# A change to a kernel

A Trainium2 kernel in Tile for eight cores. Each change is traced through the code before it is run; then its result is given, and at the end why.

## The inputs

From the reference program:

~~~python
D_MODEL = 1024
BATCH = 1
SEQ = 1024
DEPTH = 1
CTX_LEN = 256
GRID_W = 64
A_CHUNK = 2 * GRID_W
A_WIDTH = D_MODEL
A_GROUPS = 8
A_GROUP_DIM = A_WIDTH // A_GROUPS
GLA_HEADS = 4
GLA_DK = D_MODEL // 2
GLA_DV = D_MODEL
GLA_HEAD_K = GLA_DK // GLA_HEADS
GLA_HEAD_V = GLA_DV // GLA_HEADS
GLA_GATE_RANK = 16
GLA_TAU = 16.0
GLA_CHUNK = 64
N_EXPERTS = 16
N_EXPERT_GROUPS = 4
EXPERTS_PER_GROUP = N_EXPERTS // N_EXPERT_GROUPS
TOP_K = 2
D_EXPERT = 3 * D_MODEL // 2
MOE_BLOCK = 128
EPS = 1e-6
IN_SIZES = (2 * A_WIDTH, GLA_DK, GLA_DK, GLA_DV, GLA_DV, GLA_GATE_RANK, GLA_GATE_RANK, 2 * D_MODEL)
IN_COLS = sum(IN_SIZES)
kernel_name = "hybrid_gmlp_gla_moe_diffusion_block"
_drawn_inputs = setup_float32
def setup_float32(seed: int = 0) -> dict:
    key = jax.random.key(0)
    ks = iter(jax.random.split(key, 32))
    nrm = lambda shape, std: jax.random.normal(next(ks), shape, jnp.float32) * std
    L = DEPTH
    return {
        "x": nrm((BATCH, SEQ, D_MODEL), 1.0),
        "c": nrm((BATCH, D_MODEL), 1.0),
        "ctx": nrm((BATCH, CTX_LEN, D_MODEL), 1.0),
        "c_ctx": nrm((D_MODEL,), 1.0),
        "w_mod": nrm((L, D_MODEL, 6 * D_MODEL), 0.5 * D_MODEL ** -0.5),
        "b_mod": nrm((L, 6 * D_MODEL), 0.01),
        "g_norm1": 1.0 + nrm((L, D_MODEL), 0.01),
        "g_norm2": 1.0 + nrm((L, D_MODEL), 0.01),
        "w_in": nrm((L, D_MODEL, IN_COLS), D_MODEL ** -0.5),
        "w_gate2": nrm((L, 2, GLA_GATE_RANK, GLA_DK), GLA_GATE_RANK ** -0.5),
        "b_gate2": nrm((L, 2, GLA_DK), 0.1),
        "gla_norm_g": 1.0 + nrm((L, GLA_DV), 0.01),
        "sgu_ln_g": 1.0 + nrm((L, A_WIDTH), 0.01),
        "sgu_ln_b": nrm((L, A_WIDTH), 0.01),
        "sgu_w": nrm((L, A_GROUPS, A_CHUNK, A_CHUNK), A_CHUNK ** -0.5),
        "sgu_b": 1.0 + nrm((L, A_GROUPS, A_CHUNK), 0.01),
        "w_branch_a": nrm((L, A_WIDTH, D_MODEL), A_WIDTH ** -0.5),
        "w_branch_b": nrm((L, GLA_DV, D_MODEL), GLA_DV ** -0.5),
        "b_branch": nrm((L, 2 * D_MODEL), 0.01),
        "w_out": nrm((L, D_MODEL, D_MODEL), D_MODEL ** -0.5),
        "w_router": nrm((D_MODEL, N_EXPERTS), D_MODEL ** -0.5),
        "b_router": nrm((N_EXPERTS,), 0.01),
        "w_exp_gate": nrm((L, N_EXPERTS, D_MODEL, D_EXPERT), D_MODEL ** -0.5),
        "w_exp_up": nrm((L, N_EXPERTS, D_MODEL, D_EXPERT), D_MODEL ** -0.5),
        "w_exp_down": nrm((L, N_EXPERTS, D_EXPERT, D_MODEL), D_EXPERT ** -0.5),
        "g_final": 1.0 + nrm((D_MODEL,), 0.01),
    }
def setup_float32(seed=0):
    import zlib
    import numpy as np
    out = dict(_drawn_inputs(seed))
    spreads = {}
    factors = {'ctx': 3.81,
     'c_ctx': 5.384,
     'g_norm1': 5.775,
     'g_norm2': 18.203,
     'b_gate2': 4.632,
     'gla_norm_g': 99.708,
     'sgu_ln_g': 94.17,
     'sgu_ln_b': 92.332,
     'sgu_b': 64.0,
     'b_branch': 28.855,
     'b_router': 33.769,
     'g_final': 168.021}
    for name, (base, spread) in spreads.items():
        noise = np.random.default_rng([zlib.crc32(name.encode()), seed]).standard_normal(out[name].shape)
        drawn = base * np.exp(spread * noise) if base else spread * noise
        out[name] = __import__('jax').numpy.asarray(drawn.astype(out[name].dtype))
    for name, factor in factors.items():
        out[name] = (out[name] * factor).astype(out[name].dtype)
    return out
def setup_inputs():
    return {k: jnp.asarray(v).astype(jnp.bfloat16) for k, v in setup_float32(0).items()}
~~~

## The kernel

This version passes the check below. Parts that the changes do not touch are left out, as marked.

~~~python
import math
from concourse import mybir
import concourse.bass as bass
from concourse.kernels.custom_comms.mesh import (
    tile_mesh_allgather_device,
    tile_mesh_alltoall_device,
)
BF = mybir.dt.bfloat16
F32 = mybir.dt.float32
I32 = mybir.dt.int32
U32 = mybir.dt.uint32
ALU = mybir.AluOpType
ACTF = mybir.ActivationFunctionType
AXL = mybir.AxisListType
AX = ("core_a", "core_b", "hbm")
RG = [list(range(8))]
EPS = 1e-6
CAP = 192
OV = 64
K = 1024
def input_shard_spec():
    return {
        "x": (None, AX, None),
        "ctx": (None, AX, None),
        "gla_norm_g": (None, AX),
        "w_exp_gate": (None, AX, None, None),
        "w_exp_up": (None, AX, None, None),
        "w_exp_down": (None, AX, None, None),
    }
def kernel(tc, ins, outs):
    nc = tc.nc
    V, S, G, T, SY = nc.vector, nc.scalar, nc.gpsimd, nc.tensor, nc.sync
# ... lines 33 to 35 left out
    dp = tc.tile_pool(name="dram", bufs=1, space=bass.MemoryType.DRAM)
    with sp as sp, bp as bp, pp as pp, dp as dp:
        cnt = [0]
        def small(shape, dt=F32, name=None):
            cnt[0] += 1
            return sp.tile(shape, dt, name=name or f"sm{cnt[0]}")
        def big(shape, dt, off, name):
            return bp.tile(shape, dt, offset=int(off * K), name=name)
        def ps(shape, dt=F32):
            cnt[0] += 1
            return pp.tile(shape, dt, name=f"ps{cnt[0]}", tag="ps")
        def rsqrt(out, src, eps=EPS, steps=3):
            shp = [src.shape[0], src.shape[1]]
            v, t = small(shp), small(shp)
            V.tensor_scalar(v[:], src, eps, None, op0=ALU.add)
            yi = out.bitcast(I32)
            V.tensor_scalar(yi, v[:].bitcast(I32), 1, None, op0=ALU.logical_shift_right)
            V.tensor_scalar(yi, yi, -1.0, float(0x5F3759DF), op0=ALU.mult, op1=ALU.add)
            V.tensor_scalar(v[:], v[:], -0.5, None, op0=ALU.mult)
            for _ in range(steps):
                V.tensor_tensor(t[:], out, out, op=ALU.mult)
                V.tensor_tensor(t[:], t[:], v[:], op=ALU.mult)
                V.scalar_tensor_tensor(out, t[:], 1.5, out, op0=ALU.add, op1=ALU.mult)
        def ag(out, in_, stream=None):
            tile_mesh_allgather_device(tc, out, in_, "R p f -> S p R f", replica_groups=RG, stream=stream)
        def split(hi, lo, src):
            S.copy(hi, src)
            V.tensor_tensor(lo, src, hi, op=ALU.subtract)
        def acc(out, pairs, first=True, last=True):
            n = len(pairs)
            for i, (l, r) in enumerate(pairs):
                T.matmul(out, lhsT=l, rhs=r, start=(first and i == 0), stop=(last and i == n - 1))
        order_sp = tc.manual_schedule(engines={mybir.EngineType.SP})
        order_sp.__enter__()
        pid = SY.partition_id()
        hd = pid // 2
        cvec = small([128, 2, 8], BF)
        SY.dma_start(out=cvec[:, 0], in_=ins["c"][0].rearrange("(p k) -> p k", k=8))
        SY.dma_start(out=cvec[:, 1], in_=ins["c_ctx"].rearrange("(p k) -> p k", k=8))
        rows = small([64, 128], BF)
        SY.dma_start(out=rows[24:30], in_=ins["b_mod"][0].rearrange("(s q) -> s q", q=1024)[:, bass.ds(pid * 128, 128)])
        S.dma_start(out=rows[0:8], in_=ins["g_norm1"][0].rearrange("(r p) -> r p", p=128))
        wmod = big([128, 6, 8, 128], BF, 118, "wmod")
        wm = ins["w_mod"][0].rearrange("(p k) f -> p k f", k=8)
        xt = big([128, 1024], BF, 130, "xt")
        ct = big([32, 1024], BF, 132, "ct")
        for m in (1, 0):
            SY.dma_start(out=wmod[:, m], in_=wm[:, :, bass.ds(pid * 128 + 1024 * m, 128)])
        S.dma_start(out=xt[:], in_=ins["x"][0])
        S.dma_start(out=ct[:], in_=ins["ctx"][0])
        S.dma_start(out=rows[8:16], in_=ins["g_norm2"][0].rearrange("(r p) -> r p", p=128))
        S.dma_start(out=rows[16:24], in_=ins["g_final"].rearrange("(r p) -> r p", p=128))
        S.dma_start(out=rows[32:33], in_=ins["gla_norm_g"][0].rearrange("(r p) -> r p", p=128))
        SY.dma_start(out=rows[30:31], in_=ins["b_branch"][:, bass.ds(pid * 128, 128)])
        SY.dma_start(out=rows[31:32], in_=ins["b_branch"][:, bass.ds(pid * 128 + 1024, 128)])
        SY.dma_start(out=rows[33:35], in_=ins["b_gate2"][0, :, bass.ds(hd * 128, 128)])
        wi = ins["w_in"][0].rearrange("(k p) f -> p k f", p=128)
        wlr = small([128, 8, 32], BF, "wlr")
        SY.dma_start(out=wlr[:], in_=wi[:, :, 5120:5152])
        winK = big([128, 8, 128], BF, 166, "winK")
        winVV = big([128, 2, 8, 128], BF, 168, "winVV")
# ... lines 97 to 99 left out
        def wcols(dst, c0):
            SY.dma_start(out=dst, in_=wi[:, :, bass.ds(c0, 128)])
        wcols(winK[:], hd * 128 + 2560)
        wcols(winVV[:, 0], pid * 128 + 3072)
        def load_mod2():
            for m in range(2, 6):
                SY.dma_start(out=wmod[:, m], in_=wm[:, :, bass.ds(pid * 128 + 1024 * m, 128)])
        wg2 = small([64, 2, 128], BF)
        V.memset(wg2[:], 0.0)
        for d in range(2):
            for a in range(2):
                SY.dma_start(out=wg2[32 * a + 16 * d : 32 * a + 16 * d + 16, d], in_=ins["w_gate2"][0, d, :, bass.ds(hd * 128, 128)])
        ones = small([128, 128], BF, "ones")
        G.memset(ones[:], 1.0)
        ident = small([128, 128], BF, "ident")
        G.affine_select(out=ident[:], in_=ones[:], pattern=[[1, 128]], compare_op=ALU.is_equal, fill=0.0, base=0, channel_multiplier=-1)
# ... lines 116 to 120 left out
        G.affine_select(out=mask[:, 0], in_=ones[:], pattern=[[1, 128]], compare_op=ALU.is_ge, fill=0.0, base=0, channel_multiplier=-1)
        G.memset(mask[0:64, 0, 64:128], 0.0)
        G.affine_select(out=mask[:, 1], in_=ones[:], pattern=[[-1, 128]], compare_op=ALU.is_ge, fill=0.0, base=0, channel_multiplier=1)
        G.memset(mask[64:128, 1, 0:64], 0.0)
        tri = small([128, 128], BF, "tri")
        G.affine_select(out=tri[:], in_=ones[:], pattern=[[1, 128]], compare_op=ALU.is_ge, fill=0.0, base=-1, channel_multiplier=-1)
# ... lines 127 to 166 left out
        def modpart(m0, m1):
            n = m1 - m0
            pm = ps([128, n, 4])
            for m in range(m0, m1):
                for k in range(8):
                    T.matmul(pm[:, m - m0], lhsT=wmod[:, m, k], rhs=sc[:, k], start=(k == 0), stop=(k == 7))
            mine = small([128, n, 2], F32)
            V.tensor_tensor(mine[:], pm[:, :, 0:2], vec[:, 24 + m0 : 24 + m1].unsqueeze(2).broadcast_to([128, n, 2]), op=ALU.add)
            V.tensor_tensor(mine[:], mine[:], pm[:, :, 2:4], op=ALU.add)
            mv_ = small([128, 8, n, 2], F32)
            ag(mv_[:].rearrange("p r a b -> p r (a b)"), mine[:].rearrange("p a b -> p (a b)"))
            return mv_
        mod1 = modpart(0, 2)
        xT = small([128, 8, 128], BF, "xT")
# ... lines 181 to 183 left out
        own = ((xt, 128, 0), (ct, 32, 1))
        for (src, n, col) in own:
            S.activation(junk[:n], src[:], ACTF.Square, accum_out=ss[:n, col : col + 1])
        V.tensor_scalar(ss[:], ss[:], 1.0 / 1024, None, op0=ALU.mult)
        rr = small([128, 2])
        rsqrt(rr[:], ss[:])
        xr = []
        for (src, n, col) in own:
            dg = big([n, 128], F32, 138 + 0.5 * col, f"dg{col}")
            V.tensor_scalar(dg[:], ident_f[:n], rr[:n, col : col + 1], None, op0=ALU.mult)
            pt = ps([128, 8, n], BF)
            for k in range(8):
                T.transpose(pt[:, k], src[:, k * 128 : (k + 1) * 128], ident[:n, :n])
            xsb = xT if col == 0 else big([128, 8, n], BF, 139, "xTc")
            S.copy(xsb[:], pt[:])
            prb = ps([128, n])
            T.matmul(prb[:], lhsT=ones_f[:n], rhs=dg[:, :n], start=True, stop=True)
            xr_ = big([128, 8, n], F32, 142 + 4 * col, f"xr{col}")
            V.tensor_tensor(xr_[:], xsb[:], prb[:].unsqueeze(1).broadcast_to([128, 8, n]), op=ALU.mult)
            xr.append(xr_)
        A = small([128, 8, 2])
        V.scalar_tensor_tensor(
            A[:], mod1[:, :, 1], 1.0, vec[:, 0:8].unsqueeze(2).broadcast_to([128, 8, 2]), op0=ALU.add, op1=ALU.mult
        )
        hsx = big([128, 2, 8, 128], BF, 176, "hsx")
        hsc = big([128, 8, 2, 32], BF, 172, "hsc")
        h32 = big([128, 8, 128], F32, 147, "h32")
        c32 = big([128, 8, 32], F32, 151, "c32")
        hx_hi = big([128, 8, 8, 128], BF, 0, "hx_hi")
        hx_lo = big([128, 8, 8, 128], BF, 16, "hx_lo")
        hcx = big([128, 8, 8, 2, 32], BF, 32, "hcx")
        hT = [hx_hi, hx_lo]
        V.tensor_tensor(c32[:], xr[1][:], A[:, :, 1:2].broadcast_to([128, 8, 32]), op=ALU.mult)
        V.tensor_tensor(c32[:], c32[:], mod1[:, :, 0, 1:2].broadcast_to([128, 8, 32]), op=ALU.add)
        V.tensor_copy(hsc[:, :, 0], c32[:])
        V.tensor_tensor(hsc[:, :, 1], c32[:], hsc[:, :, 0], op=ALU.subtract)
        ag(hcx[:].rearrange("p r k a t -> p r (k a t)"), hsc[:].rearrange("p k a t -> p (k a t)"), stream="c")
        for k in range(8):
            if k < 6:
                S.activation(hsx[:, 0, k], xr[0][:, k], ACTF.Identity, scale=A[:, k, 0:1], bias=mod1[:, k, 0, 0:1])
            else:
                V.tensor_scalar(hsx[:, 0, k], xr[0][:, k], A[:, k, 0:1], mod1[:, k, 0, 0:1], op0=ALU.mult, op1=ALU.add)
        ag(hx_hi[:].rearrange("p r k t -> p r (k t)"), hsx[:, 0].rearrange("p k t -> p (k t)"), stream="b")
        for k in range(8):
            V.tensor_scalar(h32[:, k], xr[0][:, k], A[:, k, 0:1], mod1[:, k, 0, 0:1], op0=ALU.mult, op1=ALU.add)
        V.tensor_tensor(hsx[:, 1], h32[:], hsx[:, 0], op=ALU.subtract)
        KA = [(k, a) for k in range(8) for a in range(2)]
        plr = ps([32, 160])
        acc(plr[:, 0:128], [(wlr[:, k], hsx[:, a, k]) for k, a in KA])
        acc(plr[:, 128:160], [(wlr[:, k], hsc[:, k, a]) for k, a in KA])
        lro = small([64, 160], BF, "lro")
        V.tensor_copy(lro[0:32], plr[:])
        V.tensor_tensor(lro[32:64], plr[:], lro[0:32], op=ALU.subtract)
        lrA = big([64, 8, 160], BF, 158, "lrA")
        ag(lrA[:], lro[:], stream="d")
        ag(hx_lo[:].rearrange("p r k t -> p r (k t)"), hsx[:, 1].rearrange("p k t -> p (k t)"), stream="b")
        C_U, C_R, C_GB, C_GA = winU, winB2[:, 0], winB2[:, 1], winB2[:, 2]
        wcols(winQ[:], hd * 128 + 2048)
# ... lines 242 to 245 left out
        load_mod2()
        def wload(nm, off):
            w = big([128, 8, 1024], BF, off, nm)
            for j in range(4):
                SY.dma_start(
                    out=w[:, 2 * j : 2 * j + 2],
                    in_=ins[nm][0].rearrange("(k p) f -> p k f", p=128)[:, 2 * j : 2 * j + 2],
                )
            return w
        def eload(nm_, e, off):
            n = 12 if nm_ == "w_exp_down" else 8
            w = big([128, n, 12288 // n], BF, off, f"{nm_}{e}")
            src = ins[nm_][0, e].rearrange("(k p) f -> p k f", p=128)
            for j in range(0, n, 2):
                SY.dma_start(out=w[:, j : j + 2], in_=src[:, j : j + 2])
            return w
        sgw = big([128, 8, 128], BF, 102, "sgw")
        SY.dma_start(out=sgw[:], in_=ins["sgu_w"][0].rearrange("g t s -> t g s"))
        wab = [wload("w_branch_a", 142)]
        sgb = small([1, 8, 128], BF, "sgb")
        SY.dma_start(out=sgb[:], in_=ins["sgu_b"][0:1])
        lng = big([128, 1024], BF, 114, "lng")
        SY.dma_start(out=lng[:], in_=ins["sgu_ln_g"].broadcast_to([128, 1024]))
        lnb = big([128, 1024], BF, 116, "lnb")
        SY.dma_start(out=lnb[:], in_=ins["sgu_ln_b"].broadcast_to([128, 1024]))
        wr = small([128, 8, 16], BF, "wr")
        SY.dma_start(out=wr[:], in_=ins["w_router"].rearrange("(k p) e -> p k e", p=128))
        br = small([1, 16], BF, "br")
        SY.dma_start(out=br[:], in_=ins["b_router"].rearrange("(a e) -> a e", a=1))
        gate0 = eload("w_exp_gate", 0, 118)
        qT = big([128, 1024], F32, 60, "qT")
        kT = big([128, 1280], F32, 64, "kT")
        v = big([128, 10, 128], F32, 69, "v")
        sndA = big([128, 8, 256], F32, 40, "sndA")
        sndB = big([128, 8, 384], F32, 48, "sndB")
        hTc = big([128, 8, 2, 8, 32], BF, 182, "hTc")
        def half(a, h, k):
            return hT[a][:, 4 * h : 4 * h + 4, k]
        for a2 in range(2):
            V.tensor_copy(hTc[:, :, a2].rearrange("p k r t -> p r k t"), hcx[:, :, :, a2])
        pkc = ps([128, 256])
        acc(pkc[:], [(winK[:, k], hTc[:, k, a2].rearrange("p r t -> p (r t)")) for k, a2 in KA])
        S.copy(kT[:, 0:256], pkc[:])
        for j in range(2):
            p = ps([128, 128])
            acc(p[:], [(hTc[:, k, a, 4 * j : 4 * j + 4].rearrange("p r t -> p (r t)"), winVV[:, 0, k]) for k, a in KA])
            S.copy(v[:, j], p[:])
        pkq = [ps([128, 512]) for _ in range(4)]
        for a in range(2):
            for i, p in enumerate(pkq):
                pass
                acc(p[:], [((winK, winQ)[i // 2][:, k], half(a, i % 2, k)) for k in range(8)], first=(a == 0), last=(a == 1))
        for i, p in enumerate(pkq):
            if i < 2:
                S.copy(kT[:, 256 + 512 * i : 768 + 512 * i], p[:])
            else:
                V.tensor_copy(qT[:, 512 * (i - 2) : 512 * (i - 2) + 512], p[:])
        qb = small([128, 1], F32, "qb")
# ... lines 304 to 306 left out
        for d in range(2):
            bg = vec[:, 33 + d : 34 + d]
            for j, (t0, n) in enumerate(((0, 256), (256, 512), (768, 512))):
                p = ps([128, 512])
                rhs = lrA[:, :, 128:160] if j == 0 else lrA[:, 4 * j - 4 : 4 * j, 0:128]
                T.matmul(p[:, :n], lhsT=wg2[:, d], rhs=rhs, start=True, stop=True)
                S.activation(a0[:, d, t0 : t0 + n], p[:, :n], ACTF.Abs, bias=bg)
                V.tensor_scalar(zm[:, d, t0 : t0 + n], p[:, :n], bg, 0.0, op0=ALU.add, op1=ALU.min)
        S.activation(a0[:], a0[:], ACTF.Exp, scale=-1.0)
        for d in range(2):
            S.activation(a0[:, d], a0[:, d], ACTF.Ln, bias=1.0)
        b = big([128, 2, 1280], F32, 74, "b")
        for d in range(2):
            V.tensor_tensor(zm[:, d], zm[:, d], a0[:, d], op=ALU.subtract)
            if d == 0:
                V.tensor_tensor_scan(b[:, d], rmask[:], zm[:, d], 0.0, op0=ALU.mult, op1=ALU.add)
            else:
                V.tensor_tensor_scan(b[:, d, ::-1], rmask[:], zm[:, d, ::-1], 0.0, op0=ALU.mult, op1=ALU.add)
        dl = small([128, 2, 20], F32, "dl")
        qi = big([128, 2, 1024], F32, 94, "qi")
        ki = big([128, 2, 1280], F32, 102, "ki")
        ks = big([128, 2, 1280], F32, 84, "ks")
        for d in range(2):
            last = 63 if d == 0 else 0
            S.activation(dl[:, d], b[:, d].rearrange("p (n c) -> p n c", c=64)[:, :, last], ACTF.Exp, scale=1.0 / 16)
            S.activation(ki[:, d], b[:, d], ACTF.Exp, scale=-1.0 / 16)
            S.activation(qi[:, d], b[:, d, 256:], ACTF.Exp, scale=1.0 / 16, bias=qb[:])
            V.tensor_tensor(ki[:, d], kT[:], ki[:, d], op=ALU.mult)
            V.tensor_tensor(qi[:, d], qT[:], qi[:, d], op=ALU.mult)
            G.tensor_tensor(
                ks[:, d].rearrange("p (n c) -> p n c", c=64),
                ki[:, d].rearrange("p (n c) -> p n c", c=64),
                dl[:, d].unsqueeze(2).broadcast_to([128, 20, 64]),
                op=ALU.mult,
            )
        for r in range(8):
            p = ps([128, 256])
            acc(p[:], [(hT[a][:, r, k], winVV[:, :, k]) for k, a in KA])
            V.tensor_copy(v[:, 2 + r], p[:, 0:128])
            S.copy(sndA[:, r, 0:128], p[:, 128:256])
        S.activation(sndA[:, :, 0:128], sndA[:, :, 0:128], ACTF.Gelu_apprx_tanh)
        def cproj(c0, h):
            p = ps([128, 512])
            acc(p[:], [(c0[:, k], half(a, h, k)) for k, a in KA])
            return p
        hb = small([128, 3], F32, "hb")
        V.tensor_scalar(hb[:], vec[:, 30:33], 0.5, None, op0=ALU.mult)
        def gate(gi, c0, h):
            p = cproj(c0, h)
            S.activation(
                sndB[:, 4 * h : 4 * h + 4, 128 * gi : 128 + 128 * gi],
                p[:].rearrange("p (r t) -> p r t", t=128),
                ACTF.Tanh,
                scale=0.5,
                bias=hb[:, gi : gi + 1],
            )
        def rproj(h):
            p = cproj(C_R, h)
            tr = big([128, 512], F32, 32 + 2 * h, f"tr{h}")
            S.activation(tr[:], p[:], ACTF.Tanh, scale=0.5)
            V.scalar_tensor_tensor(tr[:], tr[:], 1.0, p[:], op0=ALU.add, op1=ALU.mult)
            V.tensor_scalar(
                sndB[:, 4 * h : 4 * h + 4, 256:384], tr[:].rearrange("p (r t) -> p r t", t=128), hb[:, 2:3], None, op0=ALU.mult
            )
        mod2 = modpart(2, 6)
        def md(seg, k):
            return mod2[:, k, seg - 2, 0:1]
        wrf = small([128, 8, 16], F32)
        V.tensor_copy(wrf[:], wr[:])
# ... lines 376 to 384 left out
        for h in range(2):
            p = cproj(C_U, h)
            S.activation(sndA[:, 4 * h : 4 * h + 4, 128:256], p[:].rearrange("p (r t) -> p r t", t=128), ACTF.Gelu_apprx_tanh)
        rcvA = big([128, 8, 256], F32, 158, "rcvA")
        tile_mesh_alltoall_device(tc, rcvA[:], sndA[:], replica_groups=RG, stream="b")
        pw = ps([128, 8, 128], BF)
        for g in range(8):
            T.transpose(pw[:, g], sgw[:, g], ident[:])
        sgT = big([128, 8, 128], BF, 112, "sgT")
        S.copy(sgT[:], pw[:])
        ksT = big([128, 2, 10, 128], F32, 74, "ksT")
        for d in range(2):
            for (j0, n) in ((0, 4), (4, 4), (8, 2)):
                p = ps([128, 4, 128])
                for i in range(n):
                    T.transpose(p[:, i], ks[:, d, 128 * (j0 + i) : 128 * (j0 + i) + 128], ident_f[:])
                S.copy(ksT[:, d, j0 : j0 + n], p[:, :n])
        att = big([128, 2, 8, 128], F32, 60, "att")
        for d in range(2):
            for j in range(2):
# ... lines 405 to 412 left out
        def state(d, i):
            return st[d][:, i - 1] if i < 4 else Sb[d][:, order[d][i] - 4]
        def steps(g):
            for d in range(2):
                kvp = [ps([128, 2, 128]) for _ in range(2)]
                todo = range(4 * g, min(4 * g + 4, 19))
                for i in todo:
                    c = order[d][i]
                    pr = slice(64 * (c % 2), 64 * (c % 2) + 64)
                    T.matmul(kvp[c % 2][:, i % 4 // 2], lhsT=ksT[pr, d, c // 2], rhs=v[pr, c // 2], start=True, stop=True)
                for i in todo:
                    c = order[d][i]
                    kv = kvp[c % 2][:, i % 4 // 2]
                    if i == 0:
                        V.tensor_copy(state(d, 1), kv)
                    else:
                        V.scalar_tensor_tensor(state(d, i + 1), state(d, i), dl[:, d, c : c + 1], kv, op0=ALU.mult, op1=ALU.add)
        steps(0)
# ... lines 431 to 437 left out
        steps(4)
        gate(0, C_GA, 0)
        vgt = rcvA[:, :, 0:128]
        bst = small([128, 2, 6])
# ... lines 442 to 456 left out
        for j in range(2):
            p = ps([128, 4, 128])
            for i in range(4):
                r = 4 * j + i
                T.matmul(p[:, i], lhsT=v[:, 2 + r], rhs=att[:, 0, r], start=True, stop=False)
                for d in range(2):
                    for hh in range(2):
                        c = 2 * r + hh
                        T.matmul(
                            p[:, i, 64 * hh : 64 * hh + 64],
                            lhsT=Sb[d][:, c],
                            rhs=qi[:, d, 64 * c : 64 * c + 64],
                            start=False,
                            stop=False,
                            skip_group_check=True,
                        )
                T.matmul(p[:, i], lhsT=v[:, 2 + r], rhs=att[:, 1, r], start=False, stop=True)
            S.copy(osnd[:, 4 * j : 4 * j + 4], p[:])
        orc = big([128, 8, 128], F32, 78, "orc")
        tile_mesh_alltoall_device(tc, orc[:], osnd[:], replica_groups=RG, stream="c")
        AT = big([128, 2, 8, 128], BF, 36, "AT")
        for j in range(2):
            jj = slice(4 * j, 4 * j + 4)
            p = ps([128, 4, 128])
            for i in range(4):
                g = 4 * j + i
                acc(p[:, i], [(vnh[:, 0, g], sgT[:, g]), (vnh[:, 1, g], sgT[:, g]), (ones[0:1, :], sgb[:, g])])
            u = rcvA[:, jj, 128:256]
            V.tensor_tensor(u, p[:], u, op=ALU.mult)
            split(AT[:, 0, jj], AT[:, 1, jj], u)
        gate(0, C_GA, 1)
        rcvB = big([128, 8, 384], F32, 0, "rcvB")
        tile_mesh_alltoall_device(tc, rcvB[:], sndB[:], replica_groups=RG, stream="b")
        GA_, GB_, SR_ = slice(0, 128), slice(128, 256), slice(256, 384)
        wab.append(wload("w_branch_b", 44))
        wab.append(wload("w_out", 20))
        down0 = eload("w_exp_down", 0, 166)
        osq = big([128, 8, 128], F32, 64, "osq")
        S.activation(osq[:], orc[:], ACTF.Square)
        po = ps([128, 4])
        for h in range(4):
            acc(po[:, h : h + 1], [(osq[:, 2 * h + j], o256[:]) for j in range(2)])
        ro = small([128, 4])
        rsqrt(ro[:], po[:])
        dgo = big([128, 4, 128], F32, 72, "dgo")
        for h in range(4):
            V.tensor_scalar(dgo[:, h], ident_f[:], ro[:, h : h + 1], None, op0=ALU.mult)
        def lin(w, src, j):
            p = ps([128, 4, 128])
            for i in range(4):
                d = 4 * j + i
                acc(p[:, i], [(w[:, k, 128 * d : 128 * d + 128], src[:, a, k]) for k, a in KA])
            return p
        gat = big([128, 8, 128], F32, 60, "gat")
        ya = [lin(wab[0], AT, 0)]
        prb = ps([128, 4, 128])
        T.matmul(prb[:], lhsT=ones_f[:], rhs=dgo[:], start=True, stop=True)
        ya.append(lin(wab[0], AT, 1))
        BT32 = big([128, 8, 128], F32, 68, "BT32")
        V.tensor_tensor(BT32[:], orc[:], rcvB[:, :, SR_], op=ALU.mult)
        for j in range(2):
            V.tensor_tensor(BT32[:, j::2], BT32[:, j::2], prb[:], op=ALU.mult)
        BT = big([128, 2, 8, 128], BF, 82, "BT")
        split(BT[:, 0], BT[:, 1], BT32[:])
        for j in range(2):
            jj = slice(4 * j, 4 * j + 4)
            V.scalar_tensor_tensor(gat[:, jj], rcvB[:, jj, GA_], 1.0, ya[j][:], op0=ALU.add, op1=ALU.mult)
        warm = small([128, 2])
        S.activation(warm[:, 0:1], gat[:, 7, 0:1], ACTF.Exp, scale=0.0)
        yb = [lin(wab[1], BT, j) for j in range(2)]
        up0 = eload("w_exp_up", 0, 142)
        down1 = eload("w_exp_down", 1, 48)
        GT32 = big([128, 8, 128], F32, 86, "GT32")
        GT = big([128, 2, 8, 128], BF, 90, "GT")
        for j in range(2):
            jj = slice(4 * j, 4 * j + 4)
            V.scalar_tensor_tensor(GT32[:, jj], rcvB[:, jj, GB_], 1.0, yb[j][:], op0=ALU.add, op1=ALU.mult)
            V.tensor_tensor(GT32[:, jj], gat[:, jj], GT32[:, jj], op=ALU.add)
            split(GT[:, 0, jj], GT[:, 1, jj], GT32[:, jj])
        g1h = small([128, 8])
        V.tensor_scalar(g1h[:], mod2[:, :, 0, 0], 0.5, None, op0=ALU.mult)
        A2 = small([128, 8])
        V.scalar_tensor_tensor(A2[:], mod2[:, :, 2, 0], 1.0, vec[:, 8:16], op0=ALU.add, op1=ALU.mult)
        yo = [lin(wab[2], GT, j) for j in range(2)]
        x1 = small([128, 8, 128], F32, "x1")
        sq = big([128, 8, 128], BF, 102, "sq")
        hA = big([128, 8, 128], F32, 94, "hA")
        hi = big([128, 8, 128], BF, 98, "hi")
        lo = big([128, 8, 128], BF, 100, "lo")
        for j in range(2):
            jj = slice(4 * j, 4 * j + 4)
            for k in range(4 * j, 4 * j + 4):
                V.scalar_tensor_tensor(x1[:, k], yo[j][:, k % 4], g1h[:, k : k + 1], xT[:, k], op0=ALU.mult, op1=ALU.add)
                V.tensor_scalar(hA[:, k], x1[:, k], A2[:, k : k + 1], None, op0=ALU.mult)
            split(hi[:, jj], lo[:, jj], hA[:, jj])
            S.activation(sq[:, jj], x1[:, jj], ACTF.Square)
        pr2, pl, ph = ps([128, 1]), ps([128, 16]), ps([128, 8, 128], BF)
        for j in range(2):
            kk = range(4 * j, 4 * j + 4)
            acc(pr2[:], [(sq[:, k], o1024[:]) for k in kk], first=(j == 0), last=(j == 1))
            acc(pl[:], [((hi, lo)[a][:, k], wr[:, k]) for a in range(2) for k in kk], first=(j == 0), last=(j == 1))
            for k in kk:
                T.transpose(ph[:, k], hi[:, k], ident[:])
        r2 = small([128, 1])
        rsqrt(r2[:], pr2[:], steps=2)
        ag_s = big([128, 1024], BF, 12, "ag_s")
        S.activation(ag_s[:], ph[:].rearrange("p a b -> p (a b)"), ACTF.Copy, scale=r2[:])
        h2d = dp.tile([1024, 1024], BF, name="h2d")
        tile_mesh_allgather_device(tc, h2d[:], ag_s[:], "R p f -> S (R p) f", replica_groups=RG, stream="b")
        lg = small([128, 16])
        V.scalar_tensor_tensor(lg[:], pl[:], r2[:], cb[:], op0=ALU.mult, op1=ALU.add)
        nm = small([128, 1])
        V.tensor_reduce(nm[:], lg[:], axis=AXL.X, op=ALU.max, negate=True)
        pr_ = small([128, 4, 4])
        S.activation(pr_[:].rearrange("p a b -> p (a b)"), lg[:], ACTF.Exp, bias=nm[:])
        pairs = small([128, 4, 6])
        V.tensor_tensor(pairs[:, :, 0:3], pr_[:, :, 0:3], pr_[:, :, 1:4], op=ALU.add)
        V.tensor_tensor(pairs[:, :, 3:5], pr_[:, :, 0:2], pr_[:, :, 2:4], op=ALU.add)
        V.tensor_tensor(pairs[:, :, 5:6], pr_[:, :, 0:1], pr_[:, :, 3:4], op=ALU.add)
# ... lines 576 to 591 left out
        pall = small([128, 8, 16], U32, "pall")
        ag(pall[:], pay[:], stream="c")
        eq = small([128, 2, 8, 2], F32, "eq")
        for i in range(2):
# ... lines 596 to 598 left out
        M = Mp[:, 7:15]
# ... lines 600 to 609 left out
        P_ = big([128, 8, 2, CAP], BF, 72, "P_")
        PT = big([128, 3, 1024], BF, 78, "PT")
        xg = big([128, 8, 2, CAP], BF, 84, "xg")
        xs = big([128, 3, 1024], BF, 0, "xs")
        hh = big([128, 2, 12, CAP], BF, 90, "hh")
# ... lines 615 to 617 left out
        def gather(p, xrow):
            pc_, ix = small([128, 2]), small([128, 1], I32)
            V.tensor_copy(pc_[:], p[:])
            V.scalar_tensor_tensor(ix[:], pc_[:, 1:2], 128.0, pc_[:, 0:1], op0=ALU.mult, op1=ALU.add)
            G.indirect_dma_start(
                out=xrow, out_offset=None, in_=h2d[:, :], in_offset=bass.IndirectOffsetOnAxis(ap=ix[:, 0:1], axis=0)
            )
        def slotsum(parts, rhs):
            p = ps([128, 2])
            for sl, lh, e in parts:
                for r in range(8):
                    T.matmul(p[sl], lhsT=lh(r), rhs=rhs(r, e), start=(r == 0), stop=(r == 7))
            return p
        def tok(r, e):
            return prc[:, r]
        def wt(r, e):
            return whl[:, r, e]
# ... lines 635 to 666 left out
        def transposed(dst, p):
            V.tensor_tensor(dst, p, sh2.unsqueeze(2).broadcast_to([128, 8, p.shape[2]]), op=ALU.add)
        def pt_block(dst, get):
            p = ps([128, 8, 128], BF)
            for r in range(8):
                for (sl, src) in get(r):
                    T.transpose(p[sl, r], src, ident[:])
            S.copy(dst, p[:].rearrange("p a b -> p (a b)"))
        for sb in range(2):
            pt_block(PT[:, sb], lambda r: [(slice(0, 128), P_[:, r, sb, 0:128])])
        pt_block(PT[:, 2], lambda r: [(slice(64 * e, 64 * e + 64), P_[:, r, e, 128:192]) for e in range(2)])
        for sb in (0, 2, 1):
            p = ps([128, 8, 128], BF)
            for d in range(8):
                T.transpose(p[:, d], xs[:, sb, 128 * d : 128 * d + 128], ident[:])
            if sb < 2:
                transposed(xg[:, :, sb, 0:128], p[:])
            else:
                for e in range(2):
                    transposed(xg[:, :, e, 128:192], p[:, :, 64 * e : 64 * e + 64])
        gate1 = eload("w_exp_gate", 1, 0)
        up1 = eload("w_exp_up", 1, 24)
        wexp = [(gate0, up0, down0), (gate1, up1, down1)]
        def gate_up(e, src, n, dst):
            for f in range(12):
                p = ps([128, 2, n])
                for i in range(2):
                    w = wexp[e][i]
                    for k in range(8):
                        T.matmul(p[:, i], lhsT=w[:, k, 128 * f : 128 * f + 128], rhs=src(k), start=(k == 0), stop=(k == 7))
                S.activation(dst(f), p[:, 0], ACTF.Silu)
                V.tensor_tensor(dst(f), dst(f), p[:, 1], op=ALU.mult)
        for e in range(2):
            gate_up(e, lambda k: xg[:, k, e], CAP, lambda f: hh[:, e, f])
        nx = nc.values_load(nxi[0:1, 0:1], min_val=0, max_val=13)
        V.tensor_scalar(rk[:], rk[:], -float(CAP - OV), None, op0=ALU.add)
        with tc.If(nx > 0):
            with tc.For_i(0, nx, 1):
# ... lines 705 to 707 left out
                xgo = big([128, 8, 2, OV], BF, 84, "xgo")
                hho = big([128, 2, 12, OV], BF, 86, "hho")
                V.tensor_scalar(rk[:], rk[:], -float(OV), None, op0=ALU.add)
                for r in range(8):
                    for e in range(2):
                        V.tensor_scalar(Po[:, r, e], iota[:, 0:OV], rk[:, r, e : e + 1], None, op0=ALU.is_equal)
                ob = [(slice(64 * e, 64 * e + 64), lambda r, e=e: Po[:, r, e], e) for e in range(2)]
                gather(slotsum(ob, tok), xso[:])
                V.tensor_reduce(swt[:, 3:4], slotsum(ob, wt)[:], axis=AXL.X, op=ALU.add)
                pt_block(PTo[:], lambda r: [(slice(64 * e, 64 * e + 64), Po[:, r, e]) for e in range(2)])
                p = ps([128, 8, 128], BF)
                for d in range(8):
                    T.transpose(p[:, d], xso[:, 128 * d : 128 * d + 128], ident[:])
                for e in range(2):
                    transposed(xgo[:, :, e], p[:, :, 64 * e : 64 * e + 64])
                for e in range(2):
                    gate_up(e, lambda k: xgo[:, k, e], OV, lambda f: hho[:, e, f])
                yo_ = big([128, 1024], BF, 76, "yo_")
                for j, (k0, n) in enumerate(pieces):
                    cs_ = slice(128 * k0, 128 * (k0 + n))
                    p = ps([128, 128 * n])
                    for e in range(2):
                        acc(p[64 * e : 64 * e + 64], [(hho[:, e, f], wexp[e][2][:, f, cs_]) for f in range(12)])
                    V.tensor_scalar(yo_[:, cs_], p[:], swt[:, 3:4], None, op0=ALU.mult)
                    for d in range(n):
                        for th_ in range(2):
                            p = ps([128, 512])
                            dd = k0 + d
                            T.matmul(p[:], lhsT=yo_[:, 128 * dd : 128 * dd + 128], rhs=PTo[:, 512 * th_ : 512 * th_ + 512], start=True, stop=True)
                            ysl = ys[j][:, 4 * th_ : 4 * th_ + 4, d]
                            V.scalar_tensor_tensor(ysl, p[:].rearrange("p (r t) -> p r t", t=128), md(5, dd), ysl, op0=ALU.mult, op1=ALU.add)
        gfb = big([128, 1024], BF, 142, "gfb")
        SY.dma_start(out=gfb[:], in_=ins["g_final"].rearrange("(a d) -> a d", a=1).broadcast_to([128, 1024]))
        yx = big([128, 3, 1024], BF, 84, "yx")
        yr = [big([128, 8, n, 128], BF, 118 + 2 * k0, f"yr{k0}") for k0, n in pieces]
        def down(j):
            k0, n = pieces[j]
            cs_ = slice(128 * k0, 128 * (k0 + n))
            for e in range(2):
                p = ps([128, 128 * n])
                acc(p[:], [(hh[:, e, f, 0:128], wexp[e][2][:, f, cs_]) for f in range(12)])
                V.tensor_scalar(yx[:, e, cs_], p[:], swt[:, e : e + 1], None, op0=ALU.mult)
            p = ps([128, 128 * n])
            for e in range(2):
                acc(p[64 * e : 64 * e + 64], [(hh[:, e, f, 128:192], wexp[e][2][:, f, cs_]) for f in range(12)])
            V.tensor_scalar(yx[:, 2, cs_], p[:], swt[:, 2:3], None, op0=ALU.mult)
        def combine(j):
            k0, n = pieces[j]
            for d in range(n):
                for th_ in range(2):
                    p = ps([128, 512])
                    dd = k0 + d
                    acc(p[:], [(yx[:, sb, 128 * dd : 128 * dd + 128], PT[:, sb, 512 * th_ : 512 * th_ + 512]) for sb in range(3)])
                    ysl = ys[j][:, 4 * th_ : 4 * th_ + 4, d]
                    V.scalar_tensor_tensor(ysl, p[:].rearrange("p (r t) -> p r t", t=128), md(5, dd), ysl, op0=ALU.mult, op1=ALU.add)
            tile_mesh_alltoall_device(
                tc, yr[j][:].rearrange("p r k t -> p r (k t)"), ys[j][:].rearrange("p r k t -> p r (k t)"), replica_groups=RG, stream="bcd"[j]
            )
        def gather_x1(j):
            k0, n = pieces[j]
            p = ps([128, 128 * n])
            for i in range(n):
                T.matmul(p[:, 128 * i : 128 * i + 128], lhsT=x1[:, k0 + i], rhs=ident_f[:], start=(i == 0), stop=False, skip_group_check=True)
            return p
        def gather_sum(j, p):
            k0, n = pieces[j]
            for i in range(n):
                for r in range(8):
                    T.matmul(p[:, 128 * i : 128 * i + 128], lhsT=yr[j][:, r, i], rhs=ident[:], start=False, stop=False, skip_group_check=True)
            T.matmul(p[:], lhsT=ones[0:1, :], rhs=zrow[:, 0 : 128 * n], start=False, stop=True, skip_group_check=True)
            S.activation(junk2[:, 0 : 128 * n], p[:], ACTF.Square, accum_out=ssf[:, j : j + 1])
        zrow = big([1, 512], BF, 138, "zrow")
        G.memset(zrow[:], 0.0)
        junk2 = big([128, 512], F32, 134, "junk2")
        ssf = small([128, 3])
        down(0)
        combine(0)
        down(1)
        combine(1)
        down(2)
        x2 = [gather_x1(j) for j in range(3)]
        combine(2)
        S.activation(warm[:, 1:2], hh[:, 1, 11, 0:1], ACTF.Sqrt, scale=0.0, bias=1.0)
        for j in range(3):
            gather_sum(j, x2[j])
# ... lines 793 to 810 left out
~~~

## The check

Each version is built for the chip and then run in the instruction-level simulator with its race detector on. The run must end, and the outputs must be finite and agree with the reference within bounds. A version can fail by a data race, a semaphore race, a deadlock, NaN or inf, wrong values, a read of memory that it has not written, or a refusal by the build. The simulator fills memory that was never written with NaN and refuses most reads of bytes that still belong to an earlier tile. Tile gives a tile its slot at its first write; tiles of one tag take their slots in the order in which the code first writes them, while other ready work may be reordered; a deadlock over slots is found when the kernel is built. The race detector takes semaphore waits and drains, with what follows from them, as order. Queue order serves between TensorE's matmuls and transposes, except in the row-tile case below; on another engine it does not order a compute instruction's write after an earlier compute instruction's read, whatever the distance. It also counts as data races, when nothing orders them, two engines on one PSUM bank and 32-partition quadrant, reads included; two matmuls from different row tiles of one tiling mode into one bank and quadrant; and two Pool instructions in which different Q7 cores both read or both write the same 16 partitions, the cores being counted from each operand's start partition. A wait on an engine's compute instruction covers its earlier compute instructions. Most reads of SBUF or PSUM bytes last written under another tensor's name are refused, padding included.

## Change 1, to the kernel above

~~~diff
--- before.py
+++ after.py
@@ -69,6 +69,9 @@
         order_sp.__enter__()
         pid = SY.partition_id()
         hd = pid // 2
+        warm = small([128, 3])
+        V.memset(warm[:], 0.0)
+        S.activation(warm[:, 2:3], warm[:, 2:3], ACTF.Exp)
         cvec = small([128, 2, 8], BF)
         SY.dma_start(out=cvec[:, 0], in_=ins["c"][0].rearrange("(p k) -> p k", k=8))
         SY.dma_start(out=cvec[:, 1], in_=ins["c_ctx"].rearrange("(p k) -> p k", k=8))
@@ -219,10 +222,7 @@
         V.tensor_tensor(hsc[:, :, 1], c32[:], hsc[:, :, 0], op=ALU.subtract)
         ag(hcx[:].rearrange("p r k a t -> p r (k a t)"), hsc[:].rearrange("p k a t -> p (k a t)"), stream="c")
         for k in range(8):
-            if k < 6:
-                S.activation(hsx[:, 0, k], xr[0][:, k], ACTF.Identity, scale=A[:, k, 0:1], bias=mod1[:, k, 0, 0:1])
-            else:
-                V.tensor_scalar(hsx[:, 0, k], xr[0][:, k], A[:, k, 0:1], mod1[:, k, 0, 0:1], op0=ALU.mult, op1=ALU.add)
+            S.activation(hsx[:, 0, k], xr[0][:, k], ACTF.Identity, scale=A[:, k, 0:1], bias=mod1[:, k, 0, 0:1])
         ag(hx_hi[:].rearrange("p r k t -> p r (k t)"), hsx[:, 0].rearrange("p k t -> p (k t)"), stream="b")
         for k in range(8):
             V.tensor_scalar(h32[:, k], xr[0][:, k], A[:, k, 0:1], mod1[:, k, 0, 0:1], op0=ALU.mult, op1=ALU.add)
@@ -273,6 +273,12 @@
         br = small([1, 16], BF, "br")
         SY.dma_start(out=br[:], in_=ins["b_router"].rearrange("(a e) -> a e", a=1))
         gate0 = eload("w_exp_gate", 0, 118)
+        d0 = [None] * 3
+        def load_d0(i):
+            d0[i] = big([128, 4, 1024], BF, 166 + 8 * i, f"down0{i}")
+            src = ins["w_exp_down"][0, 0].rearrange("(k p) f -> p k f", p=128)
+            for j in (0, 2):
+                SY.dma_start(out=d0[i][:, j : j + 2], in_=src[:, 4 * i + j : 4 * i + j + 2])
         qT = big([128, 1024], F32, 60, "qT")
         kT = big([128, 1280], F32, 64, "kT")
         v = big([128, 10, 128], F32, 69, "v")
@@ -333,7 +339,7 @@
             S.activation(qi[:, d], b[:, d, 256:], ACTF.Exp, scale=1.0 / 16, bias=qb[:])
             V.tensor_tensor(ki[:, d], kT[:], ki[:, d], op=ALU.mult)
             V.tensor_tensor(qi[:, d], qT[:], qi[:, d], op=ALU.mult)
-            G.tensor_tensor(
+            V.tensor_tensor(
                 ks[:, d].rearrange("p (n c) -> p n c", c=64),
                 ki[:, d].rearrange("p (n c) -> p n c", c=64),
                 dl[:, d].unsqueeze(2).broadcast_to([128, 20, 64]),
@@ -392,6 +398,8 @@
             T.transpose(pw[:, g], sgw[:, g], ident[:])
         sgT = big([128, 8, 128], BF, 112, "sgT")
         S.copy(sgT[:], pw[:])
+        load_d0(0)
+        load_d0(2)
         ksT = big([128, 2, 10, 128], F32, 74, "ksT")
         for d in range(2):
             for (j0, n) in ((0, 4), (4, 4), (8, 2)):
@@ -474,6 +482,12 @@
             S.copy(osnd[:, 4 * j : 4 * j + 4], p[:])
         orc = big([128, 8, 128], F32, 78, "orc")
         tile_mesh_alltoall_device(tc, orc[:], osnd[:], replica_groups=RG, stream="c")
+        gate(0, C_GA, 1)
+        rcvB = big([128, 8, 384], F32, 0, "rcvB")
+        tile_mesh_alltoall_device(tc, rcvB[:], sndB[:], replica_groups=RG, stream="b")
+        GA_, GB_, SR_ = slice(0, 128), slice(128, 256), slice(256, 384)
+        wab.append(wload("w_branch_b", 44))
+        wab.append(wload("w_out", 20))
         AT = big([128, 2, 8, 128], BF, 36, "AT")
         for j in range(2):
             jj = slice(4 * j, 4 * j + 4)
@@ -484,13 +498,6 @@
             u = rcvA[:, jj, 128:256]
             V.tensor_tensor(u, p[:], u, op=ALU.mult)
             split(AT[:, 0, jj], AT[:, 1, jj], u)
-        gate(0, C_GA, 1)
-        rcvB = big([128, 8, 384], F32, 0, "rcvB")
-        tile_mesh_alltoall_device(tc, rcvB[:], sndB[:], replica_groups=RG, stream="b")
-        GA_, GB_, SR_ = slice(0, 128), slice(128, 256), slice(256, 384)
-        wab.append(wload("w_branch_b", 44))
-        wab.append(wload("w_out", 20))
-        down0 = eload("w_exp_down", 0, 166)
         osq = big([128, 8, 128], F32, 64, "osq")
         S.activation(osq[:], orc[:], ACTF.Square)
         po = ps([128, 4])
@@ -521,11 +528,13 @@
         for j in range(2):
             jj = slice(4 * j, 4 * j + 4)
             V.scalar_tensor_tensor(gat[:, jj], rcvB[:, jj, GA_], 1.0, ya[j][:], op0=ALU.add, op1=ALU.mult)
-        warm = small([128, 2])
         S.activation(warm[:, 0:1], gat[:, 7, 0:1], ACTF.Exp, scale=0.0)
         yb = [lin(wab[1], BT, j) for j in range(2)]
         up0 = eload("w_exp_up", 0, 142)
+        load_d0(1)
         down1 = eload("w_exp_down", 1, 48)
+        def wd(e, f):
+            return d0[f // 4][:, f % 4] if e == 0 else down1[:, f]
         GT32 = big([128, 8, 128], F32, 86, "GT32")
         GT = big([128, 2, 8, 128], BF, 90, "GT")
         for j in range(2):
@@ -537,7 +546,17 @@
         V.tensor_scalar(g1h[:], mod2[:, :, 0, 0], 0.5, None, op0=ALU.mult)
         A2 = small([128, 8])
         V.scalar_tensor_tensor(A2[:], mod2[:, :, 2, 0], 1.0, vec[:, 8:16], op0=ALU.add, op1=ALU.mult)
-        yo = [lin(wab[2], GT, j) for j in range(2)]
+        first = [ps([128, 128]) for _ in range(4)]
+        for kh in range(2):
+            for d in range(4):
+                acc(
+                    first[d][:],
+                    [(wab[2][:, k, 128 * d : 128 * d + 128], GT[:, a, k]) for a in range(2) for k in range(4 * kh, 4 * kh + 4)],
+                    first=(kh == 0),
+                    last=(kh == 1),
+                )
+        second = lin(wab[2], GT, 1)
+        yo = [p[:] for p in first] + [second[:, i] for i in range(4)]
         x1 = small([128, 8, 128], F32, "x1")
         sq = big([128, 8, 128], BF, 102, "sq")
         hA = big([128, 8, 128], F32, 94, "hA")
@@ -546,10 +565,11 @@
         for j in range(2):
             jj = slice(4 * j, 4 * j + 4)
             for k in range(4 * j, 4 * j + 4):
-                V.scalar_tensor_tensor(x1[:, k], yo[j][:, k % 4], g1h[:, k : k + 1], xT[:, k], op0=ALU.mult, op1=ALU.add)
+                V.scalar_tensor_tensor(x1[:, k], yo[k], g1h[:, k : k + 1], xT[:, k], op0=ALU.mult, op1=ALU.add)
+            S.activation(sq[:, jj], x1[:, jj], ACTF.Square)
+            for k in range(4 * j, 4 * j + 4):
                 V.tensor_scalar(hA[:, k], x1[:, k], A2[:, k : k + 1], None, op0=ALU.mult)
             split(hi[:, jj], lo[:, jj], hA[:, jj])
-            S.activation(sq[:, jj], x1[:, jj], ACTF.Square)
         pr2, pl, ph = ps([128, 1]), ps([128, 16]), ps([128, 8, 128], BF)
         for j in range(2):
             kk = range(4 * j, 4 * j + 4)
@@ -559,7 +579,7 @@
                 T.transpose(ph[:, k], hi[:, k], ident[:])
         r2 = small([128, 1])
         rsqrt(r2[:], pr2[:], steps=2)
-        ag_s = big([128, 1024], BF, 12, "ag_s")
+        ag_s = big([128, 1024], BF, 56, "ag_s")
         S.activation(ag_s[:], ph[:].rearrange("p a b -> p (a b)"), ACTF.Copy, scale=r2[:])
         h2d = dp.tile([1024, 1024], BF, name="h2d")
         tile_mesh_allgather_device(tc, h2d[:], ag_s[:], "R p f -> S (R p) f", replica_groups=RG, stream="b")
@@ -686,7 +706,7 @@
                     transposed(xg[:, :, e, 128:192], p[:, :, 64 * e : 64 * e + 64])
         gate1 = eload("w_exp_gate", 1, 0)
         up1 = eload("w_exp_up", 1, 24)
-        wexp = [(gate0, up0, down0), (gate1, up1, down1)]
+        wexp = [(gate0, up0), (gate1, up1)]
         def gate_up(e, src, n, dst):
             for f in range(12):
                 p = ps([128, 2, n])
@@ -727,7 +747,7 @@
                     cs_ = slice(128 * k0, 128 * (k0 + n))
                     p = ps([128, 128 * n])
                     for e in range(2):
-                        acc(p[64 * e : 64 * e + 64], [(hho[:, e, f], wexp[e][2][:, f, cs_]) for f in range(12)])
+                        acc(p[64 * e : 64 * e + 64], [(hho[:, e, f], wd(e, f)[:, cs_]) for f in range(12)])
                     V.tensor_scalar(yo_[:, cs_], p[:], swt[:, 3:4], None, op0=ALU.mult)
                     for d in range(n):
                         for th_ in range(2):
@@ -745,11 +765,11 @@
             cs_ = slice(128 * k0, 128 * (k0 + n))
             for e in range(2):
                 p = ps([128, 128 * n])
-                acc(p[:], [(hh[:, e, f, 0:128], wexp[e][2][:, f, cs_]) for f in range(12)])
+                acc(p[:], [(hh[:, e, f, 0:128], wd(e, f)[:, cs_]) for f in range(12)])
                 V.tensor_scalar(yx[:, e, cs_], p[:], swt[:, e : e + 1], None, op0=ALU.mult)
             p = ps([128, 128 * n])
             for e in range(2):
-                acc(p[64 * e : 64 * e + 64], [(hh[:, e, f, 128:192], wexp[e][2][:, f, cs_]) for f in range(12)])
+                acc(p[64 * e : 64 * e + 64], [(hh[:, e, f, 128:192], wd(e, f)[:, cs_]) for f in range(12)])
             V.tensor_scalar(yx[:, 2, cs_], p[:], swt[:, 2:3], None, op0=ALU.mult)
         def combine(j):
             k0, n = pieces[j]
~~~

### Trace

1. The hunks, in the diff's order.
   - (a) `warm` becomes `[128, 3]`, is made at the start and memset, and an early Exp runs on column 2.
   - (b) All eight `hsx[:, 0, k]` writes go to ScalarE.
   - (c) `load_d0(i)` is defined: three 8 KiB tiles at 166, 174 and 182 in place of `down0` (24 KiB at 166).
   - (d) The `ks` product moves from Pool to VectorE.
   - (e) `load_d0(0)` and `load_d0(2)` are issued after `sgT`.
   - (f) `gate(0, C_GA, 1)`, `rcvB` and its all-to-all, and the `w_branch_b` and `w_out` loads move ahead of the `AT` loop; the `down0` load goes.
   - (g) The later `warm` tile goes, `load_d0(1)` comes after `up0`, and `wd(e, f)` is defined.
   - (h) `yo` is built from four `[128, 128]` PSUM tiles plus one `lin`.
   - (i) `x1`, `sq` and `hA` are reordered.
   - (j) `ag_s` moves from offset 12 to offset 56.
   - (k) `wexp` loses its third member, and the down matmuls use `wd`.

2. Hunk (a). `V.memset(warm[:], 0.0)` writes all three columns before `S.activation(warm[:, 2:3], warm[:, 2:3], ACTF.Exp)` reads one, and Tile inserts the wait for that pair. The later uses write columns 0 and 1 and read `gat` and `hh`. Those inputs were there before. The growth is a few bytes.

3. Hunk (b). The operands `scale=A[:, k, 0:1]` and `bias=mod1[:, k, 0, 0:1]` are `[128, 1]` pointers, as k = 0 to 5 already used; ScalarE accepts them. `hsx[:, 0]` is still fully written before the allgather and before `h32 - hsx[:, 0]`. Closed.

4. Hunk (d). The two tensor inputs start at partition 0 and lie in SBUF, so VectorE may take them. `dl` is broadcast with a zero step. The producers are ScalarE for `dl` and VectorE for `ki`, both tracked by Tile. No PSUM is involved.

5. Hunks (c), (e), (g). Each part is 4 · 1024 · 2 = 8192 bytes: 166 to 174, 174 to 182, 182 to 190. For i = 0, j = 0 and 2 fill rows 0 to 3 from k = 0 to 3; for i = 1 from 4 to 7; for i = 2 from 8 to 11. `wd(0, f)` gives `d0[f // 4][:, f % 4]`: f = 0 is part 0 row 0, f = 5 part 1 row 1, f = 11 part 2 row 3. The rows match.
   Are old tenants still read after the early loads? `winK` (166 to 168) and `winVV` (168 to 172) are last read in the `v` projections; `hsc` (172 to 173) earlier; `hTc` (182 to 190) in the context projections. All are before `sgT`. The offsets of `winU`, `winQ` and `winB2` are left out, so nothing is concluded about them. `rcvA` ends at 166.

6. Hunk (f). `rcvB` is 8 · 384 · 4 = 12 KiB at 0 to 12, over `hx_hi`; the last reader of `hx_hi` is `gate(0, C_GA, 1)`, which stands directly before it. `w_out` at 20 to 36 covers `hx_lo` (16 to 32) and the `tr` tiles (32 to 36), read earlier. `w_branch_b` at 44 to 60 covers part of `sndA` and all of `sndB`, whose all-to-alls precede it. `AT` at 36 to 40 touches none of these. All three parts of `sndB` are written by then. Closed on the printed lines.

7. Hunk (h). For each d, kh = 0 runs 8 matmuls with `start` on the first, kh = 1 runs 8 with `stop` on the last. Four groups are open together, so one `start` might clear another's bits. The PSUM page of the Trainium skill says the clear covers one 2 KiB bank in the quadrants written; each group has its own tile and PSUM tiles are padded to a bank, so they do not meet. Even if all were live at once: 4 + 1 (`second`) + `pr2`, `pl`, `ph` = 8, equal to the eight banks. The pool's `bufs` is left out. `yo` has 8 entries `[128, 128]`, indexed by k = 0 to 7.

8. Hunk (i). `sq` reads `x1` after its four writes, and `hA` follows with the same inputs. The order change moves no value.

9. Hunk (j). `ag_s` is `[128, 1024]` BF, 2048 bytes, now at 56 to 58. What else holds those bytes?
   - `w_branch_b`, 44 to 60: last read in `yb`, before.
   - `down1 = eload("w_exp_down", 1, 48)`: 12 · 1024 · 2 = 24576 bytes, 48 to 72. Row f lies at 48 + 2f, so row 4 is exactly 56 to 58.
   `down1` is loaded after `yb` and read by `wd(1, f)` in `down(0)` to `down(2)` at the end. Its life encloses the whole life of `ag_s`. The old place, 12 to 14, was clear of both `rcvB` and `w_out`.

10. How is such an overlap treated? The passing code gives a measure: `gat` is at 60 to 64, inside `down1`, and `V.tensor_tensor(GT32[:, jj], gat[:, jj], GT32[:, jj], op=ALU.add)` is written after the `down1` load. That reads right only if the first write of `down1` waits until `gat` is released after its last reader. So a tile in these fixed places waits for the earlier tenant's release.
   By the same rule the first write of `ag_s` waits for the release of `down1`, after the last `wd(1, f)` matmul. Those matmuls need `hh`, hence `xg`, hence the gather from `h2d`, hence the allgather that sends `ag_s`. The cycle is closed: `ag_s` waits on `down1`'s readers, and these wait on `ag_s`.

11. Could `ag_s` take the bytes first? `down1` needs the SP queue up to `load_d0(1)` and `gat`'s last read, which is `GT32` at j = 1. `ag_s` comes only after `GT` is split, 64 output-projection matmuls on each half have run, `x1`, `hi`, the transposes and `rsqrt` are done. In code order and in readiness `down1` comes first. Should a builder not hold the slot, row 4 of `down1` would be overwritten, and `wd(1, 4)` would read bytes written under the name `ag_s`.

12. Hunk (k). `wd(e, f)[:, cs_]` has the shape of the old slice, and no printed line still asks for `wexp[e][2]`. Closed.

13. Weighing. The splits, the early gate and the projection order hold on the printed lines. The new place of `ag_s` inside a live `down1` fails on any schedule in which `down1` is placed first, which is the one to expect. The forecast is a slot deadlock found at the build; a refused read of foreign bytes is the next most likely form.

Verdict before the run: it deadlocks (chance of passing: 9 in 100).

### Result

The version deadlocked.

~~~text
concourse.bass_interp.DeadlockException: Deadlock detected!
Tile zrow_3277 (needed by I-3278, InstMemset from kernel.py::800) is waiting for a slot of tag 'offset=141312 bytes=1024 bufs=1 align_bytes=32' of pool 'big' (bufs=1); live tiles on the bytes of that tag's free slots: w_exp_gate0_408.
Tile ag_s_1828 (needed by I-1829, InstActivation from kernel.py::583) is waiting for a slot of tag 'offset=57344 bytes=2048 bufs=1 align_bytes=32' of pool 'big' (bufs=1); live tiles on the bytes of that tag's free slots: w_exp_down1_1599.
Tile yr4_3275 (needed by I-3456, InstRemoteDMABroadcastHostgenTriggerAnt from custom_comms/mesh.py::135) is waiting for a slot of tag 'offset=129024 bytes=4096 bufs=1 align_bytes=32' of pool 'big' (bufs=1); live tiles on the bytes of that tag's free slots: w_exp_gate0_408.
If tiles on the same bytes must be live at the same time, give one of them other bytes, for example with offset= or a larger ring window.
Core 0, ins I-1835, InstRemoteDMABroadcastHostgenTriggerAnt from custom_comms/mesh.py::144 deadlocked waiting for instruction I-1829, InstActivation from kernel.py::583 to complete in instruction I-1835
Core 0, ins I-1836, InstRemoteWaitInc from custom_comms/mesh.py::156 deadlocked waiting for instruction I-1835, InstRemoteDMABroadcastHostgenTriggerAnt from custom_comms/mesh.py::144 to complete in instruction I-1836
Core 0, ins I-1920, InstDMACopy from kernel.py::642 deadlocked waiting for instruction I-1836, InstRemoteWaitInc from custom_comms/mesh.py::156 to complete in instruction I-1920
Core 0, ins I-1944, InstDMACopy from kernel.py::642 deadlocked waiting for instruction I-1836, InstRemoteWaitInc from custom_comms/mesh.py::156 to complete in instruction I-1944
Core 0, ins I-2071, InstMatmult from kernel.py::701 deadlocked waiting for instruction I-1920, InstDMACopy from kernel.py::642 to complete in instruction I-2071
[cut]
~~~

## Trying a fix

Steps 9 and 10 found it: `ag_s_1828`, needed by I-1829 at offset 57344 (56 KiB), waits on live `w_exp_down1_1599`; I-1835, I-1836, I-1920 and matmul I-2071 follow. The message is cut. `ag_s` needs bytes outside `down1`; offset 12 was proved by the passing kernel.

~~~diff
--- before.py
+++ after.py
@@ -580,5 +580,5 @@
         r2 = small([128, 1])
         rsqrt(r2[:], pr2[:], steps=2)
-        ag_s = big([128, 1024], BF, 56, "ag_s")
+        ag_s = big([128, 1024], BF, 12, "ag_s")
         S.activation(ag_s[:], ph[:].rearrange("p a b -> p (a b)"), ACTF.Copy, scale=r2[:])
         h2d = dp.tile([1024, 1024], BF, name="h2d")
~~~

At 12 to 14 KiB `ag_s` lies above `rcvB` and `xs` and below `w_out`; `hx_hi` is released after the early gate, and `gate1` comes later and can wait for the allgather. That breaks the cycle with `down1`. The `zrow` and `yr4` waits on `gate0` should clear once the experts run. The unseen risk is a race or wrong value in the other hunks, which the build stop hid; the traced lines show none. Chance of passing: 88 in 100.

The patched version passed the check.

The run confirms that moving `ag_s` back to 12 cures the fault for the check, and that the remaining hunks pass together; none was tested alone, and the patched version was not run on a chip. Only the new place of `ag_s` is given up. "proved by the passing kernel" covers only that kernel's order; this run extends it. On the printed lines 40 to 42 is another place, free after `sndA` is sent, though left-out lines may hold it.

## Why change 1 failed

Tile keeps the first writes of overlapping tiles with fixed offsets in program order, each waiting for the last use of the earlier tile on its bytes. So a later tile that an earlier tenant's last reader depends on can never get its bytes. Before the change, 12 to 14 kept `ag_s` clear of `down1`; `gate1`, which covers that place, is loaded only after the gather and `xs`, so its wait closes no cycle.

On a chip. The build stops while the instructions are being ordered, so no program exists and nothing reaches a chip.

The trace in hindsight. The forecast was right, for the right cause. Steps 9 and 10 decided it.

Step 5 is false in one detail: `winK` is last read in the `pkq` projections, not in the `v` projections. That is still before `sgT`, so the step's conclusion stands. Step 6 is loose in one detail: `w_out` at 20 to 36 covers only 20 to 32 of `hx_lo`. It also calls all three parts of `sndB` written, but only the calls of `gate(0, C_GA, ...)` are printed; the calls that write the other two parts lie in left-out lines. The offsets of `winU`, `winQ` and `winB2` stay unknown, but the patched version keeps `load_d0(0)` and `load_d0(2)` where the change put them and passes, so these early loads do no harm. It also keeps the four `first` tiles with `second`, `pr2`, `pl` and `ph`, which settles the `bufs` doubt of step 7 for this order.

Step 11's "64 output-projection matmuls on each half" holds: each half has 4 outputs times 16 pairs. Its alternative, an overwritten row, was not run.

To carry over. When a tile with a fixed offset is moved, list every tile whose byte range covers the new place and compare first write and last read; if the last use of the tile written earlier depends on the tile written later, whichever of the two was moved, the slots deadlock.
